# A change to a kernel

A Trainium2 kernel in raw Bass. Each change is traced through the code before it is run; then its result is given, and at the end why.

## The inputs

From the reference program:

~~~python
D_MODEL = 2048
BATCH = 1
SEQ = 256
DEPTH = 1
HEAD_DIM = 64
N_MIXERS = 4
HEADS_PER_MIXER = 8
GROUP_WIDTH = HEADS_PER_MIXER * HEAD_DIM
MIX_WIDTH = N_MIXERS * GROUP_WIDTH
N_HEADS_TOTAL = N_MIXERS * HEADS_PER_MIXER
SCALE = HEAD_DIM ** -0.5
REL_BUCKETS = 32
REL_MAX_DIST = 2048
DILATED_CONFIGS = ((128, 1), (512, 4), (2048, 16))
SWA_WINDOW = 128
SWA_KV_HEADS = 2
MOBA_BLOCK = 256
MOBA_TOPK = 3
NSA_KV_HEADS = 2
NSA_CMP_BLOCK = 32
NSA_CMP_STRIDE = 16
NSA_CMP_HIDDEN = 128
NSA_SLC_BLOCK = 64
NSA_SLC_TOPN = 16
NSA_WINDOW = 512
BAND_BLOCK = 128
QUERY_CHUNK = 64
N_EXPERTS = 16
N_EXPERT_GROUPS = 4
TOPK_GROUPS = 1
TOPK_EXPERTS = 2
D_EXPERT = 512
NORM_EPS = 1e-6
NEG_INF = -1e30
KV_B = SWA_KV_HEADS * HEAD_DIM
KV_D = NSA_KV_HEADS * HEAD_DIM
IN_COLS = sum(IN_SIZES)
D_HYENA = D_MODEL // 2
HYENA_GROUPS = 8
HYENA_ORDER = 2
HYENA_SHORT = 3
FILTER_EMB = 33
FILTER_ORDER = 64
FAST_DECAY = 0.3
SLOW_DECAY = 1.5
DECAY_TARGET = 1e-2
MOD_SHIFT = 0.0
N_DIR = 2
def setup_inputs(seed=0):
    out = dict(first_inputs(seed))
    for name, value in second_inputs(seed + 1).items():
        if name != "x":
            out[name + "_2"] = value
    return out
def setup_inputs(seed=0):
    import zlib
    import numpy as np
    out = dict(_drawn_inputs(seed))
    spreads = {}
    factors = {'norm1_g': 5.647, 'nsa_pe_k': 2.715, 'sinks': 8.0, 'mix_norm_g': 7.234, 'norm2_g': 4.425}
    for name, (base, spread) in spreads.items():
        noise = np.random.default_rng([zlib.crc32(name.encode()), seed]).standard_normal(out[name].shape)
        drawn = base * np.exp(spread * noise) if base else spread * noise
        out[name] = __import__('jax').numpy.asarray(drawn.astype(out[name].dtype))
    for name, factor in factors.items():
        out[name] = (out[name] * factor).astype(out[name].dtype)
    return out
~~~

## The kernel

This version passes the check below. Parts that the changes do not touch are left out, as marked.

~~~python
import math
from contextlib import ExitStack
import numpy as np
import concourse.bass as bass
from concourse import mybir
F32 = mybir.dt.float32
F32R = mybir.dt.float32r
ACT = mybir.ActivationFunctionType
ALU = mybir.AluOpType
AX = mybir.AxisListType.X
P = 128
T = 256
TH = T // P
D = 2048
DC = D // P
# ... lines 16 to 18 left out
HALF = UNIT // 2
ARENA = 14400
SLOTS = 4
SCALE = HD ** -0.5
EPS = 1e-6
NEG = -1e30
TINY = float(np.finfo(np.float32).tiny)
N_EXP = 16
# ... lines 27 to 32 left out
ADA_UNITS = 5 * DC
# ... lines 34 to 51 left out
PHASES = [
    ("a_q", 4), ("a_k", 4), ("a_v", 4), ("c_q", 4), ("c_k", 4), ("c_v", 4), ("b_q", 4), ("small", 8),
    ("d_q", 4), ("mix_part", 12), ("mix_out", 4), ("moe", 12 * N_EXP), ("hyena", 24), ("sgu_u", 8), ("sgu_v", 8),
    ("gate_hy", 16), ("branch_hy", 8), ("gate_sgu", 16), ("branch_sgu", 8), ("out2", 16),
    ("ffn_in0", 32), ("ffn_down0", 16), ("ffn_in1", 32), ("ffn_down1", 16), ("ffn_in2", 24), ("ffn_down2", 12),
# ... lines 57 to 70 stand in the diff
FFN_BLOCKS = (4, 4, 3)
# ... lines 72 to 98 left out
def shape_tables():
# ... lines 100 to 136 left out
    lo, hi = math.log(1e-2) / 1.5, math.log(1e-2) / 0.3
# ... lines 138 to 141 left out
    order = np.zeros((P, 384), f)
    order[:, 0:256] = np.arange(256)[None, :]
    order[:, 256:384] = np.arange(P)[:, None] < np.arange(P)[None, :]
    return dict(order=order, tab=tab, onehot=onehot, owner=owner, dft_k=dft_k, dft_z=dft_z, zt=zt, decay=decay)
class Chain:
    def __init__(self, engine, sem):
        self.engine, self.sem, self.n, self.off = engine, sem, 0, 0
# ... lines 149 to 157 left out
def two_blocks(nc, d, out):
    with ExitStack() as ctx:
# ... lines 160 to 168 left out
        h_hi, h_lo = h_two[:, 0, :, :], h_two[:, 1, :, :]
# ... lines 170 to 177 left out
        ones = sb("ones", [P, P])
        mod = sb("mod", [P, 6 * DC])
        gain = sb("gain", [P, DC])
        stat = sb("stat", [P, 160])
# ... lines 182 to 184 left out
        route = sb("route", [P, 8], mybir.dt.int32)
        def at(off, *shape, parts=P):
            assert off + int(np.prod(shape)) <= ARENA
            v = arena[0:parts, off:off + int(np.prod(shape))]
            if len(shape) == 2:
                v = v.rearrange("p (a b) -> p a b", a=shape[0])
            if len(shape) == 3:
                v = v.rearrange("p (a b c) -> p a b c", a=shape[0], b=shape[1])
            return v
        ident = tab[:, TAB_ID:TAB_ID + P]
# ... lines 195 to 199 left out
        ps = ctx.enter_context(nc.psum_tensor("ps", [P, 8, 512], F32))
# ... lines 201 to 203 left out
        def sem(name):
            if name not in sems:
                sems[name] = ctx.enter_context(nc.semaphore(name))
            return sems[name]
        landed = [sem(f"landed{s}") for s in range(SLOTS)]
        ada_done, hi_ready, lo_ready, half_done = sem("ada_done"), sem("hi_ready"), sem("lo_ready"), sem("half_done")
        mod_ready = sem("mod_ready")
# ... lines 211 to 249 left out
        xhat, hf = at(0, TH, D), at(4096, DC, T)
# ... lines 251 to 257 left out
        g_tok, hid_tok = at(10496, TH, 512), at(11520, TH, 512)
        ro = 12000
        comb_sorted, comb_slot = at(12752, TH, N_EXP), at(12784, 4, 8)
# ... lines 261 to 266 stand in the diff
        hs_hi, hs_lo = (r[:, 8:16, :].rearrange("p a (b n) -> p (a b) n", n=P) for r in (r_hi, r_lo))
# ... lines 268 to 291 left out
        def run_groups(engine, phase, body, per_iter=1, before=None, after=None, unrolled=False):
# ... lines 293 to 315 left out
        def _(sp):
# ... lines 317 to 375 left out
            for t in range(16):
                for k in share(t):
                    part_weight(k)
                if t < FOURTH_HALVES - GAP_ASIDES:
# ... lines 380 to 388 stand in the diff
                    quarter = sp_units[bass.ds(first, 8)].rearrange("(j w) p n -> w p j n", w=2)[u // 4][:, :, u % 4 * 512:u % 4 * 512 + 512]
                    sp.dma_start(raw[:, n % SLOTS, :].rearrange("p (j n) -> p j n", j=4), quarter).then_inc(landed[n % SLOTS], 16)
                else:
                    sp.dma_start(raw[:, n % SLOTS, :], sp_units[bass.ds(first + u, 1)].rearrange("a p n -> (a p) n"))\
                        .then_inc(landed[n % SLOTS], 16)
            stream(group_base("hyena"), group_base("ffn_in0"))
            for part in range(3):
                for n in range(SIZE[f"ffn_in{part}"]):
# ... lines 397 to 399 left out
                    sp.wait_ge(lo_ready, 2 * unit - 6)
                    sp.dma_start(raw[:, n % SLOTS, :].rearrange("p (j n) -> p j n", j=4), quarter).then_inc(landed[n % SLOTS], 16)
                stream(group_base(f"ffn_down{part}"), group_base(f"ffn_down{part}") + SIZE[f"ffn_down{part}"] // SLOTS)
            for n in range(2 * TH):
                h, cut = n // 2, slice(n % 2 * HALF, (n % 2 + 1) * HALF)
                sp.wait_ge(sem("y_ready"), n + 1)
                sp.dma_start(out[0, h * P:(h + 1) * P, cut], x[:, h, cut]).then_inc(sem("y_stored"), 16)
            sp.wait_ge(sem("y_stored"), 32 * TH)
        @block.gpsimd
        def _(pool):
            def load(name, *pairs):
                for dst, src in pairs:
                    pool.dma_start(dst, src).then_inc(sem(name), 16)
# ... lines 413 to 431 left out
            pool.wait_ge(sem("norm_lo"), norm_count("h1", "lo", 4))
# ... lines 433 to 439 left out
            load("ld_cmp", (w1v, d["w1v"]), (w2c, d["w2kv"]), (peT, d["pe"]))
            pool.wait_ge(sem("att_out"), 16 * 2)
            toeplitz(1, toep2)
            load("ld_cmp", (w1k, d["w1k"]))
# ... lines 444 to 459 stand in the diff
                    pool.wait_ge(sem("spec_ready"), 4 * b)
                else:
                    pool.wait_ge(sem("seq_t"), 9)
                    load("ld_dftz", (at(2560, 2048), d["dft_z"]))
# ... lines 464 to 467 left out
            pool.wait_ge(sem("cols_added"), 2 + 8)
            load("ld_rowf", (row, d["norm_final_g"].partition_broadcast(P)))
        @block.scalar
        def _(act):
            def hi(g, k):
# ... lines 473 to 478 left out
                act.activation(dst, src, ACT.Copy).then_inc(hi_ready, 1)
# ... lines 480 to 483 left out
            def phase(name, step=None, per_iter=1, unrolled=False):
                def body(g, i, final):
                    for k in range(8 * per_iter):
                        if not (final and k + 3 >= 8 * per_iter):
                            hi(g, k + 3)
                        if step:
                            step(g, i, k)
                run_groups(act, name, body, per_iter, unrolled=unrolled)
            def done(g, k):
                act.wait_ge(half_done, 8 * g + (k + 1))
            def copy(dst, src):
                return act.activation(dst, src, ACT.Copy)
# ... lines 496 to 515 left out
            def norm_root(name, ready, width, src, junk, unit=None):
                if name != "h1":
                    act.activation(stat[:, 159:160], ones[:, 0:1], ACT.Sqrt)
                for h in range(1 if name in SHARED else TH):
                    if h == 0:
                        act.wait_ge(sem(ready[0]), ready[1])
                    act.activation(junk[:, h, 0:width], src[:, h, 0:width], ACT.Square,
                                   accum_out=stat[:, h:h + 1]).then_inc(sem("norm_sq"), 1)
                act.wait_ge(sem("norm_ms"), norm_count(name, "ms", 1))
                act.activation(stat[:, 4:6], stat[:, 2:4], ACT.Sqrt).then_inc(sem("norm_rt"), 1)
                if unit is not None:
                    act.wait_ge(sem("norm_rs"), norm_count(name, "rs", 1))
                    act.activation(unit[:, 0, :], src[:, 0, :], ACT.Copy, scale=stat[:, 6:7]).then_inc(sem("norm_xa"), 1)
# ... lines 529 to 532 left out
                    act.wait_ge(sem("norm_f"), norm_count(name, "f", c // 4 + 1))
# ... lines 534 to 580 left out
            def exps(first, n, sink, beside=None, dst=None, partial=False):
                if beside:
                    g, heads = group_base(beside), heads_out(dst, "q_out", lambda s: 6 + s % 2)
                for t in range(n + 1):
                    if partial and t % 6 == 4:
                        part_out(t // 6 + 1)
                    if t < n:
# ... lines 588 to 594 left out
                        for h, (lo, w) in enumerate(((0, 128), (128, 256))):
                            act.activation(prob[:, t % 2, lo:lo + w], ps[:, t % 2, lo:lo + w], ACT.Exp,
                                           scale=SCALE, bias=stat[:, 8 + 2 * (t % 2) + h:9 + 2 * (t % 2) + h],
                                           accum_out=stat[:, 120 + 2 * (t % 4) + h:121 + 2 * (t % 4) + h]).then_inc(sem("att_p"), 1)
# ... lines 599 to 651 left out
            copy(c_fourth, c_row).then_inc(sem("c_moved"), 1)
# ... lines 653 to 659 left out
            for r in range(4):
# ... lines 661 to 663 left out
                copy(cpT[0:N_CMP, :], ps[0:N_CMP, 3, :]).then_inc(sem("cmp_pt"), 1)
# ... lines 665 to 669 left out
            norm_root("mixD", ("att_out", 82), 512, mix, mix_junk)
            act.wait_ge(sem("aside_done"), ASIDE_HALVES)
            for q in range(4):
# ... lines 673 to 688 stand in the diff
                hi(gm, 1)
            norm_hi("hs", h_hi, DC, hf, 0, moe_hi)
            hi(gm, 2)
# ... lines 692 to 704 stand in the diff
                if late_at(kk) == 0:
                    load_mod(late_slot, (kk - LATE_FROM) // 5 + ADA_UNITS)
                if kk == LATE_FROM + 2:
                    act.wait_ge(sem("ld_c"), 16)
                    act.activation(late_c, late_c, ACT.Silu).then_inc(sem("c_ready"), 1)
                if k == 2 and p:
                    hidden_hi(p - 1)
# ... lines 712 to 722 stand in the diff
                    copy(row[:, q * 512:(q + 1) * 512], ps[:, 3, :]).then_inc(sem("row_ready"), 1)
                if k == 18 and p % 4 == 3 and p < 15:
                    s = p // 4
                    act.wait_ge(half_done, 8 * gm + moe_at(p) + 16)
                    copy(hs_hi, h_hi[:, :, bass.ds(P * tile_of[s], P)]).then_inc(sem("hs_hi"), 1)
# ... lines 728 to 736 left out
            for name, sem_name, src, junk, sums in (("x1", "x_moe", x, at(4096, TH, D), stat[:, 0:2]),
                                                    ("h2", "x1_rows", xhat, under_r[:, :, D:2 * D], squares)):
                for h in range(TH):
                    act.wait_ge(sem(sem_name), h + 1)
                    act.activation(junk[:, h, :], src[:, h, :], ACT.Square, accum_out=sums[:, h:h + 1]).then_inc(sem("norm_sq"), 1)
            act.wait_ge(sem("norm_ms"), norm_count("x1", "ms", 1))
            act.activation(stat[:, 84:86], stat[:, 82:84], ACT.Sqrt).then_inc(sem("norm_rt"), 1)
            act.wait_ge(sem("norm_ms"), norm_count("h2", "ms", 1))
            act.activation(stat[:, 4:6], stat[:, 2:4], ACT.Sqrt).then_inc(sem("norm_rt"), 1)
            act.wait_ge(sem("norm_rs"), norm_count("h2", "rs", 1))
            act.activation(xhat[:, 0, :], xhat[:, 0, :], ACT.Copy, scale=stat[:, 6:7]).then_inc(sem("norm_xa"), 1)
# ... lines 748 to 792 left out
            def gate_step(g, i, k):
                n = 8 * i + k
                if n == LN_AT[2]:
                    act.wait_ge(sem("ln_var"), 1)
                    act.activation(stat[:, 4:6], stat[:, 2:4], ACT.Sqrt).then_inc(sem("ln_rt"), 1)
                first_gate(g, i, k)
                if 0 <= n - GATED_AT < 8:
                    h = n - GATED_AT
                    act.wait_ge(sem("ysgu_f"), h + 1)
                    copy(r_hi[:, 8 + h, :], yf[:, h % 2, :]).then_inc(sem("ysgu_hi"), 1)
# ... lines 803 to 807 left out
            def merged_hi(g, i, k):
                act.wait_ge(sem("merged_f"), 8 * i + k + 5)
                copy(h_hi[:, bass.ds(8 * i + k, 1), :], mf[:, k % 2:k % 2 + 1, :]).then_inc(sem("merged_hi"), 1)
            phase("branch_sgu", merged_hi)
# ... lines 812 to 821 stand in the diff
                    if k == 2 and i:
                        ffn_hi(q0 + i - 1, i - 1)
# ... lines 824 to 831 stand in the diff
                phase(f"ffn_in{part}", ffn_step, per_iter=2, unrolled=True)
                phase(f"ffn_down{part}", last_step, per_iter=2 if FFN_BLOCKS[part] == 4 else 3, unrolled=True)
            norm("y", ("cols_added", SHARED["y"]), spread=False)
        @block.vector
        def _(dve):
            ch = Chain(dve, sem("dve_chain"))
            def lo(g, k):
# ... lines 839 to 843 left out
                dve.tensor_tensor(low, src, high, ALU.subtract).then_inc(lo_ready, 1)
            def phase(name, step=None, per_iter=1, links=0, early=None, unrolled=False):
                def body(g, i, final):
                    for k in range(8 * per_iter):
                        if early:
                            early(i, k)
                        if not (final and k + 3 >= 8 * per_iter):
                            lo(g, k + 3)
                        if isinstance(g, int) and 8 * g + k < GAP_AT:
                            aside(8 * g + k)
                        if step:
                            step(g, i, k)
                before = (lambda i: ch.enter(i, links)) if links else None
                run_groups(dve, name, body, per_iter, before, ch.leave if links else None, unrolled)
# ... lines 858 to 866 left out
            def norm_unit(name, width, src, spread, xh):
                if name in SHARED:
                    dve.wait_ge(sem("cols_added"), SHARED[name])
                    ch(dve.tensor_tensor_reduce(xhat[:, 1, :], src[:, 1, :], src[:, 1, :], 1.0, 0.0, ALU.mult, ALU.add, stat[:, 1:2]))
                dve.wait_ge(sem("norm_sq"), norm_count(name, "sq", 1 if name in SHARED else 2))
                dve.tensor_scalar(stat[:, 2:4], stat[:, 0:2], 1.0 / width, EPS, ALU.mult, ALU.add).then_inc(sem("norm_ms"), 1)
                dve.wait_ge(sem("norm_rt"), norm_count(name, "rt", 1))
                if spread and width == D:
                    dve.reciprocal(stat[:, 6:8], stat[:, 4:6]).then_inc(sem("norm_rs"), 1)
                    dve.wait_ge(sem("norm_rs"), norm_count(name, "rs", 1))
                else:
                    ch(dve.reciprocal(stat[:, 6:8], stat[:, 4:6]))
                if not spread:
                    return
                for h in range(1 if width == D else 0, TH):
                    dve.tensor_scalar(xh[:, h, 0:width], src[:, h, 0:width], stat[:, 6 + h:7 + h], None, ALU.mult)\
                        .then_inc(sem("norm_xh"), 1)
            def norm_split(name, dst, tiles, f, first, gain, bias, split=True, early=None, early_at=7):
                def low(c):
                    dve.wait_ge(sem("norm_hi"), norm_count(name, "hi", c // 4 + 1))
                    dve.tensor_tensor(dst[1][:, first + c:first + c + 4, :], f[:, c:c + 4, :],
                                      dst[0][:, first + c:first + c + 4, :].bitcast(F32), ALU.subtract)\
                        .then_inc(sem("norm_lo"), 1)
                for c in range(tiles):
                    if c % 2 == 0:
                        dve.wait_ge(sem("norm_t"), norm_count(name, "t", c // 2 + 1))
                    src_ps = ps[:, TURN_BANKS.get(name, range(4))[c // 2 % 4], (c % 2) * T:(c % 2 + 1) * T]
                    if bias is None:
                        ins = dve.tensor_scalar(f[:, c, :], src_ps, gain[:, c:c + 1], None, ALU.mult)
                    else:
                        ins = dve.tensor_scalar(f[:, c, :], src_ps, gain[:, c:c + 1], bias[:, c:c + 1], ALU.mult, ALU.add)
                    if c % 4 == 3:
                        ins.then_inc(sem("norm_f"), 1)
                        dve.wait_ge(sem("norm_f"), norm_count(name, "f", c // 4 + 1))
                        if split and c >= 7:
                            low(c - 7)
                        if early and c == early_at:
                            early()
                if split:
                    low(tiles - 4)
# ... lines 907 to 1003 left out
            def gated_norm_gain(section, name):
                ch(dve.scalar_tensor_tensor(gain[:, :], mod[:, section * DC:(section + 1) * DC], 1.0, col(name, DC),
                                            ALU.add, ALU.mult))
# ... lines 1007 to 1148 left out
            dve.wait_ge(mod_ready, 3 * DC // 4)
# ... lines 1150 to 1153 left out
            def gate_diag(q):
                if q == 0:
                    dve.wait_ge(mod_ready, ADA_UNITS // 4 + LATE_UNITS)
                else:
                    dve.wait_ge(sem("row_mm"), DC + 4 * q)
                for c in range(4 * q, 4 * q + 4):
                    dve.tensor_scalar(diag[:, c % 4, :], ident, mod[:, 5 * DC + c:5 * DC + c + 1], None, ALU.mult)\
# ... lines 1161 to 1179 stand in the diff
                    if not r or u % per_cb != per_cb - 1:
# ... lines 1181 to 1184 left out
                    for h in range(TH):
# ... lines 1186 to 1188 left out
                        ins = dve.tensor_tensor(o, o, acc_ps, ALU.add)
# ... lines 1190 to 1206 stand in the diff
            tri = tab[:, TAB_TRI:TAB_TRI + 16].rearrange("p (a b) -> p a b", a=4)
# ... lines 1208 to 1231 left out
            dve.wait_ge(sem("ld_router"), 48)
# ... lines 1233 to 1244 left out
            ch(dve.tensor_reduce(where[:, 0:1], where[:, 4:7], AX, ALU.add))
            ch(dve.tensor_scalar(where[:, 4:7], count_up[:, 0:3], where[:, 0:1], None, ALU.is_ge))
# ... lines 1247 to 1252 stand in the diff
                lo(gm, 0)
                lo(gm, 1)
            norm_split("hs", (h_hi, h_lo), DC, hf, 0, gain, mod[:, 3 * DC:4 * DC], early=moe_lo)
            lo(gm, 2)
            dve.wait_ge(sem("routed"), 1)
            group = [dve.value_load(route[0:1, s:s + 1], min_val=0, max_val=3) for s in range(4)]
# ... lines 1259 to 1262 left out
            ch(dve.tensor_copy(comb_slot[:, 0, :].rearrange("p (a e) -> p a e", a=TH), comb_sorted[:, :, bass.ds(4 * group[0], 4)]))
            flat = at(12752, TH * N_EXP)
# ... lines 1265 to 1276 stand in the diff
                dve.wait_ge(half_done, 8 * gm + kk + 1)
# ... lines 1278 to 1289 left out
            def expert_step(p, k, kk):
                if k == 3 and p:
                    hidden_lo(p - 1)
                if late_at(kk) == 4:
                    if kk == LATE_FROM + 4:
                        dve.wait_ge(sem("c_ready"), 2)
# ... lines 1296 to 1310 stand in the diff
                    down_out(p - 1, (k - 16) // 2, kk)
                if k == 18 and p % 4 == 3 and p < 15:
                    dve.wait_ge(half_done, 8 * gm + moe_at(p) + 16)
                    dve.tensor_copy(hs_lo, h_lo[:, :, bass.ds(P * tile_of[p // 4], P)]).then_inc(sem("hs_lo"), 1)
            def add_unsorted(cb):
                cut = slice(512 * cb, 512 * cb + 512)
                if cb == 0:
                    dve.wait_ge(sem("row_ready"), 8)
                for h in range(TH):
                    tmp = at(6144 + 512 * h, 512) if cb == 3 else at(10240, 512)
# ... lines 1321 to 1340 left out
            def scaled(name, row_sem, value, done_sem):
                norm(name, spread=False)
                dve.wait_ge(sem(row_sem), value)
                for n in range(2 * TH):
                    h, cut = n // 2, slice(n % 2 * HALF, (n % 2 + 1) * HALF)
# ... lines 1346 to 1353 left out
            dve.tensor_scalar(mean, stat[:, 0:2], 1.0 / D, EPS, ALU.mult, ALU.add).then_inc(sem("norm_ms"), 1)
            dve.wait_ge(sem("norm_ms"), norm_count("x1", "ms", 1))
            ch(dve.tensor_scalar(mean_eps, mean, EPS, None, ALU.mult))
            dve.wait_ge(sem("norm_sq"), norm_count("h2", "sq", 2))
            dve.scalar_tensor_tensor(stat[:, 2:4], squares, 1.0 / D, mean_eps, ALU.mult, ALU.add).then_inc(sem("norm_ms"), 1)
            dve.wait_ge(sem("norm_rt"), norm_count("h2", "rt", 1))
            dve.reciprocal(stat[:, 6:8], stat[:, 4:6]).then_inc(sem("norm_rs"), 1)
            dve.wait_ge(sem("norm_rs"), norm_count("h2", "rs", 1))
            dve.tensor_scalar(xhat[:, 1, :], xhat[:, 1, :], stat[:, 7:8], None, ALU.mult).then_inc(sem("norm_xh"), 1)
# ... lines 1363 to 1397 left out
            for b in range(4):
                o, q = divmod(b, 2)
                cut = slice(q * 512, (q + 1) * 512)
# ... lines 1401 to 1497 left out
            dve.wait_ge(sem("x1_rows"), 4)
# ... lines 1499 to 1510 stand in the diff
                def ffn_step(g, i, k, q0=q0):
                    if k == 3 and i:
# ... lines 1513 to 1522 stand in the diff
# ... lines 1523 to 1527 left out
        def _(pe):
            def mm(o, a, b, start=True, stop=True):
                return pe.matmul(o, a, b, start=start, stop=stop)
# ... lines 1531 to 1534 left out
            def keep_warm(n, bank):
                for _ in range(n):
                    mm(ps[:, bank, :].rearrange("p (a n) -> p a n", a=4), ident, ones[:, :].unsqueeze(1).broadcast_to([P, 4, P]))
# ... lines 1538 to 1541 left out
            def phase(name, step, per_iter=1, unrolled=False):
                def body(g, i, final):
                    for k in range(8 * per_iter):
                        pe.wait_ge(lo_ready, 8 * g + (k + 1))
                        step(g, i, k).then_inc(half_done, 1)
                run_groups(pe, name, body, per_iter, unrolled=unrolled)
# ... lines 1548 to 1624 left out
            def turn(name, tiles=DC, xh=xhat):
                pe.wait_ge(sem("norm_xh"), norm_count(name, "xh", 1 if tiles == DC else 2))
                if tiles == DC:
                    pe.wait_ge(sem("norm_xa"), norm_count(name, "xa", 1))
                for p in range(tiles // 2):
                    if p >= 4:
                        pe.wait_ge(sem("norm_f"), norm_count(name, "f", (p - 4) // 2 + 1))
                    for c in range(2):
                        for h in range(TH):
                            ins = pe.transpose(ps[:, TURN_BANKS.get(name, range(4))[p % 4], c * T + h * P:c * T + (h + 1) * P],
                                               xh[:, h, (2 * p + c) * P:(2 * p + c + 1) * P], ident)
                    ins.then_inc(sem("norm_t"), 1)
# ... lines 1637 to 1702 left out
            pe.wait_ge(sem("norm_f"), norm_count("mixA", "f", 1))
# ... lines 1704 to 1734 left out
            pe.wait_ge(sem("norm_f"), norm_count("mixC", "f", 1))
# ... lines 1736 to 1775 left out
            pe.wait_ge(sem("norm_f"), norm_count("mixB", "f", 1))
            attend(24, 16, lambda t: (slc if t < 8 else win)[0](t), lambda t: (slc if t < 8 else win)[1](t), qT2, partial=True)
            for c in range(DC):
# ... lines 1779 to 1781 left out
                mm(ps[:, ROW_BANKS[c // 4], (c % 4) * P:(c % 4 + 1) * P], ones[:, :], mix_diag[:, c, :]).then_inc(sem("row_mm"), 1)
            turn("mixD", 4, mix)
            keep_warm(3, 4)
            pe.wait_ge(sem("norm_lo"), norm_count("mixD", "lo", 1))
            def spread_row(q):
                for c in range(4 * q, 4 * q + 4):
                    pe.wait_ge(sem("diag_ready"), DC + c + 1)
                    mm(ps[:, 3, (c % 4) * P:(c % 4 + 1) * P], ones[:, :], diag[:, c % 4, :]).then_inc(sem("row_mm"), 1)
            def column_blocks(name, first, per_cb, src, hidden=None, unrolled=False, ready=None):
                def step(g, i, k):
                    u = k // 2
                    cb, kq = divmod(u, per_cb)
                    if k % 2 == 0 and kq == 0:
                        pe.wait_ge(sem("cols_added"), 2 * i + (first + cb + 1))
                    if ready and i == 0 and cb == 0 and k % 2 == 0:
                        pe.wait_ge(sem(ready), 4 * kq + 4)
                    if hidden is not None and i == 0:
# ... lines 1799 to 1805 stand in the diff
                cb = k // 2
                if k == 2:
# ... lines 1808 to 1824 stand in the diff
            mm(ps[:, 5, 0:4], before, mask[:, 0, :])
            mm(ps[:, 5, 4:8], ones[:, :], mask[:, 0, :], True, False)
            mm(ps[:, 5, 4:8], before, mask[:, 1, :], False, True)
# ... lines 1828 to 1832 left out
            pe.wait_ge(sem("hs_lo"), 2)
            for p in range(DC // 2):
                if p >= 4:
                    pe.wait_ge(sem("norm_f"), norm_count("hs", "f", (p - 4) // 2 + 1))
                for c in range(2):
                    for h in range(TH):
                        o, cut = ps[:, TURN_BANKS["hs"][p % 4], c * T:(c + 1) * T], slice(h * D + (2 * p + c) * P, h * D + (2 * p + c + 1) * P)
# ... lines 1840 to 1846 left out
            for a in range(TH):
                for h in range(TH):
                    ins = pe.transpose(ps[:, 4, (2 * a + h) * P:(2 * a + h + 1) * P], perm[:, h, a * P:(a + 1) * P], ident)
# ... lines 1850 to 1863 stand in the diff
                    c = 4 * (u % 4) + 2 * (k % 2) + j
                    for t in range(tiles):
                        bank = 2 * (u // 4) + t if p < 4 else 2 * (p % 2) + u // 4
                        src = H(c, t * P, (t + 1) * P) if p < 4 else (hs_hi[:, c, :], hs_lo[:, c, :])
                        ins = three(ps[:, bank, :], src, w(kk, j * 512, 512), c == 0, c == DC - 1)
                return ins
# ... lines 1870 to 1876 stand in the diff
                    pe.wait_ge(sem("down_out"), 16 + 4 * (q // 4 - 1))
# ... lines 1878 to 1882 left out
                                    f == 0 and (q < 4 or q % 4 == 0), f == 3 and (q < 4 or q % 4 == 3))
# ... lines 1884 to 1890 stand in the diff
                for k in range(16):
# ... lines 1892 to 1897 left out
                    if p == 0 and k < 8 and k % 2 == 0:
                        pe.wait_ge(sem("norm_lo"), norm_count("hs", "lo", k // 2 + 1))
# ... lines 1900 to 1950 left out
            for b in range(4):
                q = b % 2
                cut = slice(q * 512, (q + 1) * 512)
# ... lines 1954 to 2022 left out
            column_blocks("out2", 4, 4, H, ready="merged_lo")
# ... lines 2024 to 2038 stand in the diff
                    u = k // 2
# ... lines 2040 to 2048 stand in the diff
                phase(f"ffn_in{part}", gate_up, per_iter=2, unrolled=True)
                column_blocks(f"ffn_down{part}", 8 + 4 * part, FFN_BLOCKS[part], R, q0, unrolled=True)
# ... lines 2051 to 2121 left out
~~~

## The check

Each version is built for the chip and then run in the instruction-level simulator with its race detector on. The run must end, and the outputs must be finite and agree with the reference within bounds. A version can fail by a data race, a semaphore race, a deadlock, NaN or inf, wrong values, a read of memory that it has not written, or a refusal by the build. The simulator fills memory that was never written with NaN and refuses most reads of bytes that still belong to an earlier tile.

## Change 1, to the kernel above

~~~diff
--- before.py
+++ after.py
@@ -57,14 +57,14 @@
 ]
 NORMS = [("h1", 16), ("mixA", 4), ("mixC", 4), ("mixB", 4), ("mixD", 4), ("hm", 16), ("hs", 16), ("x1", 0), ("h2", 16), ("hf", 16), ("y", 0)]
 TURN_BANKS = {"h2": (4, 5, 6, 7), "hs": (2, 3, 6, 7), "hf": (4, 5, 6, 7)}
-SHARED = {"hm": 2 + 4, "hf": 2 + 8, "y": 2 + 20}
+SHARED = {"hf": 2 + 8, "y": 2 + 20}
 def norm_count(name, kind, n):
     for other, tiles in NORMS:
         if other == name:
             return n
         made = {"sq": 2 - (other in SHARED), "ms": 1, "rt": 1, "rs": tiles == 16, "xa": tiles == 16,
                 "xh": 2 * (tiles > 0) - (tiles == 16), "t": tiles // 2, "f": tiles // 4, "hi": tiles // 4, "lo": tiles // 4}
-        if (other == "hm" and kind in ("hi", "lo")) or (other == "hs" and kind not in ("t", "f", "hi", "lo")):
+        if (other == "hm" and kind not in ("ms", "rt", "rs")) or (other == "hs" and kind not in ("t", "f", "hi", "lo")):
             continue
         n += made[kind]
 FFN_TILES = (16, 16, 12)
@@ -261,6 +261,8 @@
         start_of, where = at(12816, 4), at(12820, 8)
         place, spot = at(12828, TH, 4), at(12836, TH)
         count_up, before = at(12864, T), at(13120, P)
+        router_wg, router_part, router_sum = at(13248, DC, 16), at(13504, DC, 16), at(13760, 16)
+        router_shift, mixed_sums = at(13776, 16), stat[:, 136:144]
         xs_hi, xs_lo = r_hi.rearrange("p c n -> p (c n)"), r_lo.rearrange("p c n -> p (c n)")
         perm_r = [n_hi.rearrange("p c n -> p (c n)")[:, 0:T], n_lo.rearrange("p c n -> p (c n)")[:, 0:T]]
         perm, perm_t = at(13248, TH, T), at(13760, TH, T)
@@ -380,9 +382,11 @@
                     aside(used + 3)
                     used += 1
             sp.wait_ge(sem("routed"), 1)
-            group = [sp.value_load(route[0:1, s:s + 1], min_val=0, max_val=3) for s in range(4)]
+            group = []
             for n in range(SIZE["moe"]):
                 p, u = moe_unit(n)
+                if p // 4 == len(group):
+                    group.append(sp.value_load(route[0:1, p // 4:p // 4 + 1], min_val=0, max_val=3))
                 sp.wait_ge(lo_ready, 2 * (BASE["moe"] + n) - 6)
                 first = 48 * group[p // 4] + (ADA_UNITS + BASE["moe"] + 12 * (p % 4))
                 if u < 8:
@@ -444,16 +448,16 @@
             pool.wait_ge(sem("cmp_hidden"), 2)
             toeplitz(3, toep)
             pool.wait_ge(sem("aside_done"), ASIDE_HALVES)
+            load("ld_router", (at(ro, DC, 16), d["router_w"]), (at(ro + 256, 16), d["router_bias"].partition_broadcast(P)))
             load("ld_x", (x[:, 1, :], x_rows[:, 1, :]))
             pool.wait_ge(sem("att_out"), 82)
             load("ld_x", (x[:, 0, :], x_rows[:, 0, :]))
             pool.wait_ge(sem("norm_lo"), norm_count("mixD", "lo", 1))
-            load("ld_router", (at(ro, DC, 16), d["router_w"]), (at(ro + 256, 16), d["router_bias"].partition_broadcast(P)),
-                 (at(12864, 384), d["order"]))
+            load("ld_router", (at(12864, 384), d["order"]))
             pool.wait_ge(sem("norm_lo"), norm_count("hs", "lo", 4))
             pool.wait_ge(half_done, 8 * group_base("moe") + 6)
             load("ld_c", (late_c, d["c_row"].partition_broadcast(P)))
-            pool.wait_ge(sem("moe_t"), N_EXP)
+            pool.wait_ge(sem("hidden_t"), N_EXP)
             load("ld_rowg", (row_x1, d["final_g"].partition_broadcast(P)))
             for b in range(4):
                 if b:
@@ -673,16 +677,28 @@
                 act.wait_ge(sem("row_mm"), 4 * q + 4)
                 copy(mix_row[:, 512 * q:512 * q + 512], ps[:, ROW_BANKS[q], :]).then_inc(sem("row_ready"), 1)
             norm_hi("mixD", r_hi, 4, mixf, 12)
-            phase("mix_out")
-            norm_root("hm", ("cols_added", SHARED["hm"]), D, x, xhat, xhat)
+            act.activation(stat[:, 159:160], ones[:, 0:1], ACT.Sqrt)
+            def turned_out(cb):
+                for h in range(TH):
+                    act.wait_ge(sem("mixed_t"), 2 * cb + h + 1)
+                    copy(hf[:, 4 * cb:4 * cb + 4, h * P:(h + 1) * P], ps[:, h, :].rearrange("p (c n) -> p c n", c=4))\
+                        .then_inc(sem("mixed_out"), 1)
+                    act.activation(xhat[:, h, 512 * cb:512 * cb + 512], x[:, h, 512 * cb:512 * cb + 512], ACT.Square,
+                                   accum_out=mixed_sums[:, 4 * h + cb:4 * h + cb + 1]).then_inc(sem("mixed_sq"), 1)
+            def mixed_step(g, i, k):
+                if k in (4, 6):
+                    turned_out(k // 2 - 2)
+            phase("mix_out", mixed_step)
+            for cb in range(2, 4):
+                turned_out(cb)
+            act.wait_ge(sem("norm_ms"), norm_count("hm", "ms", 1))
+            act.activation(stat[:, 4:6], stat[:, 2:4], ACT.Sqrt).then_inc(sem("norm_rt"), 1)
+            act.activation(stat[:, 159:160], ones[:, 0:1], ACT.Sigmoid)
+            act.wait_ge(sem("router_ready"), 3)
+            act.activation(at(ro + 272, TH, 16), at(ro + 304, TH, 16), ACT.Sigmoid).then_inc(sem("affinity"), 1)
+            act.wait_ge(sem("norm_rs"), norm_count("hm", "rs", 1))
             for h in range(TH):
-                if h:
-                    act.wait_ge(sem("norm_xh"), norm_count("hm", "xh", 1))
-                else:
-                    act.wait_ge(sem("norm_xa"), norm_count("hm", "xa", 1))
-                copy(xs_hi[:, h * D:(h + 1) * D], xhat[:, h, :]).then_inc(sem("hs_hi"), 1)
-            act.wait_ge(sem("router_mm"), 1)
-            act.activation(at(ro + 272, TH, 16), ps[:, 6:8, 0:16], ACT.Sigmoid).then_inc(sem("affinity"), 1)
+                act.activation(xs_hi[:, h * D:(h + 1) * D], x[:, h, :], ACT.Copy, scale=stat[:, 6 + h:7 + h]).then_inc(sem("hs_hi"), 1)
             gm = group_base("moe")
             def moe_hi():
                 hi(gm, 0)
@@ -692,13 +708,13 @@
             act.wait_ge(sem("routed"), 1)
             tile_of = [act.value_load(route[0:1, 4 + s:5 + s], min_val=0, max_val=1) for s in range(3)]
             def hidden_hi(q):
-                act.wait_ge(sem("moe_t"), q + 1)
+                act.wait_ge(sem("hidden_t"), q + 1)
                 if q < 4:
                     for t in range(TH):
                         ins = copy(r_hi[:, 0:4, t * P:(t + 1) * P], ps[:, 4 + t, :].rearrange("p (f n) -> p f n", f=4))
                 else:
                     ins = copy(r_hi[:, 0:4, 0:P], ps[:, 2 * (q % 2), :].rearrange("p (f n) -> p f n", f=4))
-                ins.then_inc(sem("moe_hi"), 1)
+                ins.then_inc(sem("hidden_hi"), 1)
             def expert_step(p, k, kk):
                 if kk == 0:
                     act.wait_ge(sem("norm_lo"), norm_count("hs", "lo", 4))
@@ -712,11 +728,11 @@
                 if k == 7:
                     done(gm, kk)
                     if p:
-                        act.wait_ge(sem("moe_pair"), p)
+                        act.wait_ge(sem("hidden_pair"), p)
                     if p < 4:
-                        act.activation(g_tok[:, :, :], ps[:, 0:2, :], ACT.Silu).then_inc(sem("moe_silu"), 1)
+                        act.activation(g_tok[:, :, :], ps[:, 0:2, :], ACT.Silu).then_inc(sem("hidden_silu"), 1)
                     else:
-                        act.activation(g_tok[:, 0, :], ps[:, 2 * (p % 2), :], ACT.Silu).then_inc(sem("moe_silu"), 1)
+                        act.activation(g_tok[:, 0, :], ps[:, 2 * (p % 2), :], ACT.Silu).then_inc(sem("hidden_silu"), 1)
                 if p in ROW_EXPERTS and k == 6:
                     q = ROW_EXPERTS.index(p)
                     act.wait_ge(sem("row_mm"), DC + 4 * q + 4)
@@ -812,10 +828,10 @@
             phase("out2", per_iter=2, unrolled=True)
             norm("hf", ("cols_added", SHARED["hf"]))
             def ffn_hi(q, b):
-                act.wait_ge(sem("ffn_t"), q + 1)
+                act.wait_ge(sem("hidden_t"), N_EXP + q + 1)
                 for h in range(TH):
                     ins = copy(r_hi[:, 4 * b:4 * b + 4, h * P:(h + 1) * P], ps[:, 6 + h, :].rearrange("p (f n) -> p f n", f=4))
-                ins.then_inc(sem("ffn_hi"), 1)
+                ins.then_inc(sem("hidden_hi"), 1)
             for part in range(3):
                 q0 = sum(FFN_BLOCKS[:part])
                 def ffn_step(g, i, k, q0=q0):
@@ -824,8 +840,8 @@
                     if k == 7:
                         done(g, k)
                         if q0 + i:
-                            act.wait_ge(sem("ffn_pair"), q0 + i)
-                        act.activation(g_tok[:, :, :], ps[:, 0:2, :], ACT.Silu).then_inc(sem("ffn_silu"), 1)
+                            act.wait_ge(sem("hidden_pair"), N_EXP + q0 + i)
+                        act.activation(g_tok[:, :, :], ps[:, 0:2, :], ACT.Silu).then_inc(sem("hidden_silu"), 1)
                 def last_step(g, i, k, part=part, q0=q0):
                     if i == 0 and k == 2:
                         ffn_hi(q0 + FFN_BLOCKS[part] - 1, FFN_BLOCKS[part] - 1)
@@ -1161,19 +1177,31 @@
                         .then_inc(sem("diag_ready"), 1)
             dve.wait_ge(sem("row_ready"), 4)
             dve.wait_ge(sem("ld_x"), 48)
+            def router_gain():
+                dve.wait_ge(mod_ready, ADA_UNITS // 4)
+                dve.wait_ge(sem("ld_router"), 32)
+                gated_norm_gain(4, "norm2")
+                w = at(ro, DC, 16)
+                ch(dve.tensor_tensor(router_wg, w, gain[:, :].unsqueeze(2).broadcast_to([P, DC, 16]), ALU.mult))
+                ch(dve.tensor_tensor(router_part, w, mod[:, 3 * DC:4 * DC].unsqueeze(2).broadcast_to([P, DC, 16]), ALU.mult))
+                dve.tensor_reduce(router_sum, router_part.rearrange("p c e -> p e c"), AX, ALU.add).then_inc(sem("router_ready"), 1)
             def add_mixed(g, i, k):
                 if k % 2 == 0:
                     return
                 cb = k // 2
+                if cb == 0:
+                    router_gain()
+                if cb == 1:
+                    dve.wait_ge(sem("router_mm"), 1)
+                    dve.tensor_copy(router_shift, ps[:, 0, 0:16]).then_inc(sem("router_ready"), 1)
                 cut = slice(512 * cb, 512 * cb + 512)
                 done(g, k)
                 for h in range(TH):
                     tmp = at(10976 + 512 * h, 512)
                     ch(dve.tensor_tensor(tmp, abc_sum[:, h, cut], ps[:, 4 + 2 * (cb % 2) + h, :], ALU.add))
                     ch(dve.tensor_tensor(tmp, tmp, mix_row[:, cut], ALU.mult))
-                    ins = dve.tensor_tensor(x[:, h, cut], x[:, h, cut], tmp, ALU.add)
-                ins.then_inc(sem("cols_added"), 1)
-            phase("mix_out", add_mixed, links=16)
+                    dve.tensor_tensor(x[:, h, cut], x[:, h, cut], tmp, ALU.add).then_inc(sem("cols_added" if h else "first_added"), 1)
+            phase("mix_out", add_mixed)
             def add_cols(first, per_cb):
                 def step(g, i, k):
                     u, r = divmod(k, 2)
@@ -1190,17 +1218,21 @@
                         if h:
                             ins.then_inc(sem("cols_added"), 1)
                 return step
-            dve.wait_ge(mod_ready, ADA_UNITS // 4)
-            gated_norm_gain(4, "norm2")
-            norm_unit("hm", D, x, True, xhat)
-            norm_split("hm", (h_hi, h_lo), DC, hf, 0, gain, mod[:, 3 * DC:4 * DC], split=False)
-            for h in range(TH):
-                dve.wait_ge(sem("hs_hi"), h + 1)
-                dve.tensor_tensor(xs_lo[:, h * D:(h + 1) * D], xhat[:, h, :], xs_hi[:, h * D:(h + 1) * D].bitcast(F32), ALU.subtract)\
-                    .then_inc(sem("hs_lo"), 1)
             aff, score, beat, tie = at(ro + 272, 32), at(ro + 304, 32), at(ro + 336, 128), at(ro + 464, 128)
             rank, sel = at(ro + 592, 32), at(ro + 624, 32)
             gsc, gbeat, gtie, grank, wsum = at(ro + 656, 8), at(ro + 664, 32), at(ro + 696, 32), at(ro + 728, 8), at(ro + 736, 2)
+            dve.wait_ge(sem("mixed_sq"), 8)
+            ch(dve.tensor_reduce(stat[:, 0:2], mixed_sums.rearrange("p (h c) -> p h c", h=TH), AX, ALU.add))
+            dve.tensor_scalar(stat[:, 2:4], stat[:, 0:2], 1.0 / D, EPS, ALU.mult, ALU.add).then_inc(sem("norm_ms"), 1)
+            dve.wait_ge(sem("norm_rt"), norm_count("hm", "rt", 1))
+            dve.reciprocal(stat[:, 6:8], stat[:, 4:6]).then_inc(sem("norm_rs"), 1)
+            dve.wait_ge(sem("norm_rs"), norm_count("hm", "rs", 1))
+            dve.wait_ge(sem("router_mm"), 2)
+            dve.wait_ge(sem("router_ready"), 2)
+            for h in range(TH):
+                ins = dve.scalar_tensor_tensor(score[:, 16 * h:16 * h + 16], ps[:, 2 + h, 0:16], stat[:, 6 + h:7 + h], router_shift,
+                                               ALU.mult, ALU.add)
+            ins.then_inc(sem("router_ready"), 1)
             dve.wait_ge(sem("affinity"), 1)
             ch(dve.tensor_tensor(score.rearrange("p (h e) -> p h e", h=2), aff.rearrange("p (h e) -> p h e", h=2),
                                  at(ro + 256, 16).unsqueeze(1).broadcast_to([P, 2, 16]), ALU.add))
@@ -1247,6 +1279,10 @@
             ch(dve.tensor_tensor(where[:, 1:4], where[:, 4:7], count_up[:, 0:3], ALU.add))
             dve.tensor_copy(route[0:1, 0:7], where[0:1, 0:7]).then_inc(sem("routed"), 1)
             for h in range(TH):
+                dve.wait_ge(sem("hs_hi"), h + 1)
+                dve.scalar_tensor_tensor(xs_lo[:, h * D:(h + 1) * D], x[:, h, :], stat[:, 6 + h:7 + h],
+                                         xs_hi[:, h * D:(h + 1) * D].bitcast(F32), ALU.mult, ALU.subtract).then_inc(sem("hs_lo"), 1)
+            for h in range(TH):
                 dve.tensor_scalar(perm[:, h, :], count_up, spot[:, h:h + 1], None, ALU.is_equal).then_inc(sem("perm_ready"), 1)
             gm = group_base("moe")
             def moe_lo():
@@ -1265,12 +1301,12 @@
             for s in range(1, 4):
                 ch(dve.tensor_copy(comb_slot[:, s, 0:4], flat[:, bass.ds(16 * tile_of[s - 1] + 4 * group[s], 4)]))
             def hidden_lo(q):
-                dve.wait_ge(sem("moe_hi"), q + 1)
+                dve.wait_ge(sem("hidden_hi"), q + 1)
                 for t in range(TH if q < 4 else 1):
                     bank, o = 4 + t if q < 4 else 2 * (q % 2), slice(t * P, (t + 1) * P)
                     ins = dve.tensor_tensor(r_lo[:, 0:4, o], ps[:, bank, :].rearrange("p (f n) -> p f n", f=4),
                                             r_hi[:, 0:4, o].bitcast(F32), ALU.subtract)
-                ins.then_inc(sem("moe_lo"), 1)
+                ins.then_inc(sem("hidden_lo"), 1)
             def down_out(q, cb, kk):
                 if q >= 4 and q % 4 != 3:
                     return
@@ -1296,15 +1332,15 @@
                     late_modulation((kk - LATE_FROM) // 5)
                 if k == 15:
                     done(gm, kk)
-                    dve.wait_ge(sem("moe_silu"), p + 1)
+                    dve.wait_ge(sem("hidden_silu"), p + 1)
                     if p:
-                        dve.wait_ge(sem("moe_t"), p)
+                        dve.wait_ge(sem("hidden_t"), p)
                     for t in range(TH if p < 4 else 1):
                         bank = 2 + t if p < 4 else 2 * (p % 2) + 1
                         ins = dve.scalar_tensor_tensor(hid_tok[:, t, :], g_tok[:, t, :],
                                                        comb_slot[:, p // 4, 4 * t + p % 4:4 * t + p % 4 + 1], ps[:, bank, :],
                                                        ALU.mult, ALU.mult)
-                    ins.then_inc(sem("moe_pair"), 1)
+                    ins.then_inc(sem("hidden_pair"), 1)
                 if p + 1 in ROW_EXPERTS and k == 10:
                     gate_diag(ROW_EXPERTS.index(p + 1))
                 if k >= 16 and k % 2:
@@ -1499,12 +1535,12 @@
             phase("out2", add_cols(4, 4), per_iter=2, unrolled=True)
             norm("hf", gain=col("normffn2", DC))
             def ffn_lo(q, b):
-                dve.wait_ge(sem("ffn_hi"), q + 1)
+                dve.wait_ge(sem("hidden_hi"), N_EXP + q + 1)
                 for h in range(TH):
                     o = slice(h * P, (h + 1) * P)
                     ins = dve.tensor_tensor(r_lo[:, 4 * b:4 * b + 4, o], ps[:, 6 + h, :].rearrange("p (f n) -> p f n", f=4),
                                             r_hi[:, 4 * b:4 * b + 4, o].bitcast(F32), ALU.subtract)
-                ins.then_inc(sem("ffn_lo"), 1)
+                ins.then_inc(sem("hidden_lo"), 1)
             for part in range(3):
                 q0, per_cb = sum(FFN_BLOCKS[:part]), FFN_BLOCKS[part]
                 adds = add_cols(8 + 4 * part, per_cb)
@@ -1513,10 +1549,10 @@
                         ffn_lo(q0 + i - 1, i - 1)
                     if k == 15:
                         done(g, k)
-                        dve.wait_ge(sem("ffn_silu"), q0 + i + 1)
+                        dve.wait_ge(sem("hidden_silu"), N_EXP + q0 + i + 1)
                         if q0 + i:
-                            dve.wait_ge(sem("ffn_t"), q0 + i)
-                        dve.tensor_tensor(hid_tok[:, :, :], g_tok[:, :, :], ps[:, 2:4, :], ALU.mult).then_inc(sem("ffn_pair"), 1)
+                            dve.wait_ge(sem("hidden_t"), N_EXP + q0 + i)
+                        dve.tensor_tensor(hid_tok[:, :, :], g_tok[:, :, :], ps[:, 2:4, :], ALU.mult).then_inc(sem("hidden_pair"), 1)
                 def last_step(g, i, k, q0=q0, per_cb=per_cb, adds=adds):
                     if i == 0 and k == 3:
                         ffn_lo(q0 + per_cb - 1, per_cb - 1)
@@ -1799,7 +1835,7 @@
                         if k == 2:
                             turn_hidden(hidden + per_cb - 1)
                         if cb == 0 and k % 2 == 0:
-                            pe.wait_ge(sem("ffn_lo"), hidden + kq + 1)
+                            pe.wait_ge(sem("hidden_lo"), N_EXP + hidden + kq + 1)
                     return token_major(k, kq, per_cb, 4 + 2 * (cb % 2), src)
                 phase(name, step, per_iter=2 if per_cb == 4 else 3, unrolled=unrolled or ready is not None)
             def mixed_step(g, i, k):
@@ -1808,17 +1844,44 @@
                     pe.wait_ge(sem("row_ready"), 4)
                 if k % 2 == 0:
                     pe.wait_ge(sem("cols_added"), cb + 1)
+                if k == 3:
+                    pe.wait_ge(sem("router_ready"), 1)
+                    mm(ps[:, 0, 0:16], ones[:, :], router_sum).then_inc(sem("router_mm"), 1)
+                if k in (4, 6):
+                    for h in range(TH):
+                        turn_mixed(cb - 2, h)
+                if k in (5, 7):
+                    for h in range(TH):
+                        router(cb - 2, h)
                 return token_major(k, 3, 4, 4 + 2 * (cb % 2), R, 3)
+            def turn_mixed(cb, h):
+                if h == 0:
+                    pe.wait_ge(sem("first_added"), cb + 1)
+                else:
+                    pe.wait_ge(sem("cols_added"), 2 + cb + 1)
+                if cb:
+                    pe.wait_ge(sem("mixed_out"), 2 * (cb - 1) + h + 1)
+                else:
+                    pe.wait_ge(sem("router_ready"), 2)
+                for c in range(4):
+                    ins = pe.transpose(ps[:, h, c * P:(c + 1) * P], x[:, h, (4 * cb + c) * P:(4 * cb + c + 1) * P], ident)
+                ins.then_inc(sem("mixed_t"), 1)
+            def router(cb, h):
+                pe.wait_ge(sem("mixed_out"), 2 * cb + h + 1)
+                for c in range(4 * cb, 4 * cb + 4):
+                    ins = mm(ps[:, 2 + h, 0:16], hf[:, c, h * P:(h + 1) * P], router_wg[:, c, :], c == 0, c == DC - 1)
+                return ins
             phase("mix_out", mixed_step)
-            keep_warm(8, 0)
-            turn("hm")
+            for h in range(TH):
+                turn_mixed(2, h)
+            for h in range(TH):
+                router(2, h)
+                turn_mixed(3, h)
+            for h in range(TH):
+                ins = router(3, h)
+            ins.then_inc(sem("router_mm"), 1)
+            keep_warm(6, 4)
             pe.wait_ge(sem("ld_router"), 48)
-            for c in range(DC):
-                if c % 4 == 0:
-                    pe.wait_ge(sem("norm_f"), norm_count("hm", "f", c // 4 + 1))
-                for h in range(TH):
-                    ins = mm(ps[:, 6 + h, 0:16], hf[:, c, h * P:(h + 1) * P], at(ro, DC, 16)[:, c, :], c == 0, c == DC - 1)
-            ins.then_inc(sem("router_mm"), 1)
             keep_warm(3, 5)
             pe.wait_ge(sem("group_mask"), 1)
             mask = at(ro + 728, TH, 4)
@@ -1850,14 +1913,14 @@
             ins.then_inc(sem("perm_turned"), 1)
             gm = group_base("moe")
             def turn_hidden(q):
-                pe.wait_ge(sem("moe_pair"), q + 1)
+                pe.wait_ge(sem("hidden_pair"), q + 1)
                 if 1 <= q < 4:
                     pe.wait_ge(sem("down_out"), 4 * (q - 1) + 3)
                 for t in range(TH if q < 4 else 1):
                     for f in range(4):
                         ins = pe.transpose(ps[:, 4 + t if q < 4 else 2 * (q % 2), f * P:(f + 1) * P],
                                            hid_tok[:, t, f * P:(f + 1) * P], ident)
-                ins.then_inc(sem("moe_t"), 1)
+                ins.then_inc(sem("hidden_t"), 1)
             def gate_up(p, k, kk):
                 u, tiles = k // 2, TH if p < 4 else 1
                 for j in range(2):
@@ -1870,7 +1933,7 @@
             def down(q, k, kk):
                 cb = k // 2
                 if k == 0:
-                    pe.wait_ge(sem("moe_lo"), q + 1)
+                    pe.wait_ge(sem("hidden_lo"), q + 1)
                 if k % 2 == 0 and q < 4 and 4 * q + cb >= 2:
                     pe.wait_ge(sem("down_out"), 4 * q + cb - 1)
                 if k == 0 and q >= 4 and q % 4 == 0:
@@ -1884,7 +1947,7 @@
                 return ins
             for p in range(N_EXP):
                 if p:
-                    pe.wait_ge(sem("moe_pair"), p)
+                    pe.wait_ge(sem("hidden_pair"), p)
                 if p >= 4 and p % 4 == 0:
                     pe.wait_ge(sem("hs_hi"), TH + p // 4)
                     pe.wait_ge(sem("hs_lo"), TH + p // 4)
@@ -2024,15 +2087,15 @@
             keep_warm(5, 0)
             turn("hf")
             def turn_hidden(q):
-                pe.wait_ge(sem("ffn_pair"), q + 1)
+                pe.wait_ge(sem("hidden_pair"), N_EXP + q + 1)
                 if q:
-                    pe.wait_ge(sem("ffn_lo"), q)
+                    pe.wait_ge(sem("hidden_lo"), N_EXP + q)
                 if q in (4, 8):
                     pe.wait_ge(sem("cols_added"), 2 + 8 + q)
                 for h in range(TH):
                     for f in range(4):
                         ins = pe.transpose(ps[:, 6 + h, f * P:(f + 1) * P], hid_tok[:, h, f * P:(f + 1) * P], ident)
-                ins.then_inc(sem("ffn_t"), 1)
+                ins.then_inc(sem("hidden_t"), 1)
             for part in range(3):
                 q0 = sum(FFN_BLOCKS[:part])
                 def gate_up(g, i, k, q0=q0):
@@ -2040,9 +2103,9 @@
                     if q0 + i == 0 and k < 8 and k % 2 == 0:
                         pe.wait_ge(sem("norm_lo"), norm_count("hf", "lo", k // 2 + 1))
                     if k == 0 and q0 + i:
-                        pe.wait_ge(sem("ffn_silu"), q0 + i)
+                        pe.wait_ge(sem("hidden_silu"), N_EXP + q0 + i)
                     if k == 8 and q0 + i:
-                        pe.wait_ge(sem("ffn_pair"), q0 + i)
+                        pe.wait_ge(sem("hidden_pair"), N_EXP + q0 + i)
                     if k == 2 and i:
                         turn_hidden(q0 + i - 1)
                     return token_major(k, u % 4, 4, 2 * (u // 4), H)
~~~

### Trace

1. Hunks in order.
 - `SHARED`/`norm_count`: hm leaves `SHARED` and counts only for ms, rt, rs.
 - Arena: `router_wg` 13248..13504, `router_part` 13504..13760, `router_sum` 13760..13776, `router_shift` 13776..13792; `mixed_sums` is stat 136..144.
 - SP: `group` is filled lazily by `value_load`.
 - Pool: router weights and bias load early, `order` later, all on `ld_router`; `hidden_t` replaces `moe_t`.
 - ACT: `turned_out` copies banks 0/1 to `hf`, squares x, then sqrt, sigmoid and `xs_hi` from x.
 - ACT/DVE/PE: moe_* and ffn_* semaphores merge into hidden_*, ffn counts offset by N_EXP.
 - DVE: `router_gain`, `add_mixed` with `first_added` and no links, new hm statistics, `xs_lo` moved past `routed`.
 - PE: `mixed_step`, `turn_mixed`, `router`; the old hm turn and router loop go.

2. Norm counts. Is any hm increment uncounted? ACT raises `norm_rt` once; DVE raises `norm_ms` and `norm_rs` once each. Squares use `mixed_sq`. Nothing raises sq, xa, xh, t, f, hi or lo for hm, and the new condition skips exactly those. hs still counts only t, f, hi, lo. The sums agree.

3. SP group. p=0 gives `0 == len(group)`, one load; p=4, 8, 12 give the others. An interleaved smaller p indexes an entry already present. `wait_ge(sem("routed"), 1)` precedes all loads.

4. mix_out, first trips. DVE k=1 issues lo(4), then `router_gain`, reaching `router_ready` 1, then adds block 0: `first_added` 1, `cols_added` 3 (base 2, as the old `2 + 4` shows). PE k=2 waits `row_ready` 4 and `cols_added` 2. PE k=3 waits `router_ready` 1, writes bank 0, raises `router_mm` to 1. DVE k=3 waits on that, copies bank 0, reaching `router_ready` 2. PE k=4 needs lo_ready for half 4, made at DVE k=1; then `cols_added` 3, `first_added` 1, `router_ready` 2. ACT k=4 issues hi(7), then waits `mixed_t` 1. PE does not need anything ACT issues later, so no cycle shows.

5. Middle and last trips. PE k=5 `router(0,h)` waits `mixed_out` 1 and 2. At k=6, `turn_mixed(1,h)` waits `first_added` 2, `cols_added` 4 and `mixed_out` 1+h; bank h is already drained. After the phase, `turn_mixed(2,h)` waits 3+h, `router(2,h)` 5+h, `turn_mixed(3,h)` 5+h, `router(3,h)` 7+h. ACT calls `turned_out(2)` and `(3)` after its phase, so 8 is reached.

6. PSUM. Do the accumulations disturb each other? The Trainium skill's PSUM page says a first matmul clears bits over the bank it touches. Router sums use banks 2 and 3, the mix products 4..7, turns 0 and 1: disjoint. Column 0..16 of banks 2 and 3 starts at c==0 and stops at 15, and nothing else writes those banks meanwhile. Banks holding `mix_row` are drained by `row_ready` 4 at k=2. `keep_warm(6, 4)` follows `cols_added` 5, so DVE has finished reading bank 4 for block 2.

7. DVE chain. Is tmp safe without links? Each tmp write is wrapped in `ch`; the x add alone is not, but the next write of the same tmp comes a block later, behind the `ch` waits on the other `h`'s tmp writes. `run_groups` and `Chain` are left out, so what links did for this one-group phase cannot be judged. x read in `xs_lo` is fenced by `mixed_sq` 8, which follows `mixed_t`, which follows the adds.

8. Statistics and score. stat 0..2 is written under `ch`; `norm_ms`, `norm_rt`, `norm_rs` hand over. `score` sits at ro+304 and is what ACT reads at `at(ro + 304, TH, 16)` after `router_ready` 3. Algebra: rs·(x@(gain·w)) + mod@w is the old logit. One PSUM input per instruction, SBUF scalar and SBUF in1: legal.

9. Overwrites. `perm` covers `router_wg` and `router_part`; DVE writes it after `router_mm` 2. `perm_t` covers `router_sum` and `router_shift` and comes after `perm_ready`. `xs_hi` covers `r_hi`, read by PE in mix_out; ACT waits `norm_rs`, which follows DVE's `done(g, 7)`. `hf` and `xhat` are now written during mix_out; where `abc_sum` and `mix_row` lie is left out. What lay at 12000..12272 before the early load is left out too.

10. hidden_*. moe raises pair, t, hi, lo and silu 16 times each; ffn q waits for 16+q+1, and `if q:` waits 16+q. The Pool's `hidden_t` 16 is the old threshold. Consistent.

11. `ld_router`. Pool issues weights (+16) and bias (+16), later, with no wait on `ld_router`, `load("ld_router", (at(12864, 384), d["order"]))` (+16). DVE's `dve.wait_ge(sem("ld_router"), 32)` now guards `w` and the gain products. Does anything hold the third DMA back until DVE passes that wait? Its gates are `att_out` 82 and `norm_lo` of mixD. DVE raises that `norm_lo` before mix_out, so before `router_gain`; neither gate depends on the wait at 32. The third DMA can be in flight while DVE waits.

12. Does queue order rescue it? All three go through Pool's queue, but the skill's DMA page says the 16 engines finish independently, and that with two in-flight DMAs on one semaphore a threshold can be passed by the later one's early completions. So 32 can be made of weights 16, bias 15, order 1. The old code waited only for the full 48, where the mix did not matter. The partition-broadcast bias or the weights may then be unfinished when `tensor_tensor(router_wg, w, ...)` reads. The later wait for 48 comes too late for that read.

13. Ranking. The steps above leave no certain deadlock, wrong value or bank clash in printed lines. The one open ordering is the partial threshold 32 on a semaphore with 48 outstanding. In time the early loads probably land long before, so values would likely be right; a detector judging by order rather than time would report it. The forecast is a semaphore race, with real doubt about whether same-queue increments are treated as ordered.

Verdict before the run: it fails with a semaphore race (chance of passing: 48 in 100).

### Result

The version passed the check. It also gave the right result on a Trainium2 chip.

## Why change 1 passed

A near version failed with a data race:

~~~text
PsumBankConflict: PSUM bank conflict (core 0): DVE READ(ps) and the earlier PE WRITE(ps) both use PSUM bank 2, partitions 0-31, and nothing orders them: the earlier instruction is PE instruction #2740 and engine DVE is only synchronized with PE instructions through #2716.
Prior Instruction I-13669 :  PE Matmult out=[dt.float32@ps_set+1024:[[4096, 128], [1, 16]]] in=[dt.float32@arena_set+13296:[[14400, 128], [1, 16]], dt.float32@arena_set+4864:[[14400, 128], [1, 128]]] start_tensor_calc=False stop_tensor_calc=False tile_size=(128, 128) tile_position=(0, 0) 
[cut]
~~~

From that version to this one:

~~~diff
--- before.py
+++ after.py
@@ -695,5 +695,5 @@
             act.activation(stat[:, 4:6], stat[:, 2:4], ACT.Sqrt).then_inc(sem("norm_rt"), 1)
             act.activation(stat[:, 159:160], ones[:, 0:1], ACT.Sigmoid)
-            act.wait_ge(sem("router_ready"), 2)
+            act.wait_ge(sem("router_ready"), 3)
             act.activation(at(ro + 272, TH, 16), at(ro + 304, TH, 16), ACT.Sigmoid).then_inc(sem("affinity"), 1)
             act.wait_ge(sem("norm_rs"), norm_count("hm", "rs", 1))
@@ -1192,7 +1192,7 @@
                 if cb == 0:
                     router_gain()
-                if cb == 2:
+                if cb == 1:
                     dve.wait_ge(sem("router_mm"), 1)
-                    ch(dve.tensor_copy(router_shift, ps[:, 2, 16:32]))
+                    dve.tensor_copy(router_shift, ps[:, 0, 0:16]).then_inc(sem("router_ready"), 1)
                 cut = slice(512 * cb, 512 * cb + 512)
                 done(g, k)
@@ -1229,4 +1229,5 @@
             dve.wait_ge(sem("norm_rs"), norm_count("hm", "rs", 1))
             dve.wait_ge(sem("router_mm"), 2)
+            dve.wait_ge(sem("router_ready"), 2)
             for h in range(TH):
                 ins = dve.scalar_tensor_tensor(score[:, 16 * h:16 * h + 16], ps[:, 2 + h, 0:16], stat[:, 6 + h:7 + h], router_shift,
@@ -1846,5 +1847,5 @@
                 if k == 3:
                     pe.wait_ge(sem("router_ready"), 1)
-                    mm(ps[:, 2, 16:32], ones[:, :], router_sum).then_inc(sem("router_mm"), 1)
+                    mm(ps[:, 0, 0:16], ones[:, :], router_sum).then_inc(sem("router_mm"), 1)
                 if k in (4, 6):
                     for h in range(TH):
@@ -1861,4 +1862,6 @@
                 if cb:
                     pe.wait_ge(sem("mixed_out"), 2 * (cb - 1) + h + 1)
+                else:
+                    pe.wait_ge(sem("router_ready"), 2)
                 for c in range(4):
                     ins = pe.transpose(ps[:, h, c * P:(c + 1) * P], x[:, h, (4 * cb + c) * P:(4 * cb + c + 1) * P], ident)
~~~

The easiest break is the short life of the router's shift sum in PSUM. `mm(ps[:, 0, 0:16], ones[:, :], router_sum)` writes bank 0, DVE copies it out at `cb == 1`, and PE then reuses bank 0 for `turn_mixed(0, 0)`. The copy waits for `router_mm` 1 and itself raises `router_ready` to 2. The transposes wait in the new branch `pe.wait_ge(sem("router_ready"), 2)`.

The near version put the sum in `ps[:, 2, 16:32]` and read it at `cb == 2`, half 5, before `done(g, k)`. At that half PE already runs `router(0, 0)` into `ps[:, 2, 0:16]`. The named matmul fits: `ps_set+1024` is bank 2, column 0; `arena_set+13296` is `router_wg` at c = 3; `arena_set+4864` is `hf` at c = 3, h = 0. The DVE read is likely that `tensor_copy`. Its ties to PE were `router_mm` 1 and, later, the `done(g, k)` of half 3; both precede `router(0, 0)`.

Columns 0 to 15 and 16 to 31 do not overlap. The deciding rule, in the message and on the Trainium skill's PSUM page, goes by bank and quadrant. The added increment also moves ACT's threshold to 3, and DVE waits for 2 before it reads `router_shift`.

The trace in hindsight. Step 11 is right that `order` can be in flight during the wait. Steps 12 and 13 went wrong. They took `ld_router` 32 alone, with `order` in flight, as enough for a race. They did not ask what else DVE had waited for. `dve.wait_ge(sem("ld_x"), 48)` stands just before `router_gain`, and two `ld_x` loads are issued on Pool's queue after the weights and bias. The Trainium skill's DMA page has all 16 engines post a SWDGE increment, each landing only after that engine's earlier writes. If 48 is the full `ld_x` count, it likely covers both router loads. Whether the checker reasons so is not shown. The page's warning about shared counts stands, and one correct chip run does not remove it.

Step 6 listed bank 0 only for turns and called the banks disjoint, leaving out the shift sum there. Step 4 had quoted the wait that protects it, but no step tested the DVE read against PE's next write.

To carry over. When a small PSUM result is slipped into a running phase, check that its reader is ordered against every later PE write to the same bank, other columns included. Before calling a partial DMA count a race, look for full-count waits on later loads of the same queue.
